# A change to a kernel

A Trainium2 kernel in raw Bass. Each change is traced through the code before it is run; then its result is given, and at the end why.

## The inputs

From the reference program:

~~~python
D_MODEL = 1024
BATCH = 1
SEQ = 256
DEPTH = 2
HEAD_DIM = 64
N_Q_HEADS = 8
N_KV_HEADS = 2
GQA_GROUP = N_Q_HEADS // N_KV_HEADS
ATTN_WIDTH = N_Q_HEADS * HEAD_DIM
KV_WIDTH = N_KV_HEADS * HEAD_DIM
WINDOW = 128
BLOCK = 128
CONV_WIDTH = D_MODEL - ATTN_WIDTH
CONV_KERNEL = 31
IN_PROJ_WIDTH = ATTN_WIDTH + 2 * KV_WIDTH + 2 * CONV_WIDTH
D_FF_DENSE = 2816
N_EXPERTS = 8
TOP_K = 2
D_FF_EXPERT = 3584
N_DENSE = (DEPTH + 1) // 2
N_MOE = DEPTH // 2
NORM_EPS = 1e-6
kernel_name = "hybrid_swa_sink_conformer_moe"
_drawn_inputs = setup_inputs
def setup_inputs(seed: int = 0) -> dict:
    key = jax.random.key(seed)
    ks = jax.random.split(key, 24)
    f32 = jnp.float32
    nrm = lambda k, shape, scale: jax.random.normal(k, shape, f32) * scale
    return {
        "x": nrm(ks[0], (BATCH, SEQ, D_MODEL), 1.0),
        "attn_norm_g": 1.0 + nrm(ks[1], (DEPTH, D_MODEL), 0.02),
        "w_in": nrm(ks[2], (DEPTH, D_MODEL, IN_PROJ_WIDTH), D_MODEL ** -0.5),
        "q_norm_g": 1.0 + nrm(ks[3], (DEPTH, HEAD_DIM), 0.02),
        "k_norm_g": 1.0 + nrm(ks[4], (DEPTH, HEAD_DIM), 0.02),
        "sinks": nrm(ks[5], (DEPTH, N_Q_HEADS), 0.5),
        "conv_w": nrm(ks[6], (DEPTH, CONV_KERNEL, CONV_WIDTH), CONV_KERNEL ** -0.5),
        "conv_b": nrm(ks[7], (DEPTH, CONV_WIDTH), 0.02),
        "conv_ln_g": 1.0 + nrm(ks[8], (DEPTH, CONV_WIDTH), 0.02),
        "conv_ln_b": nrm(ks[9], (DEPTH, CONV_WIDTH), 0.02),
        "w_out": nrm(ks[10], (DEPTH, D_MODEL, D_MODEL), D_MODEL ** -0.5),
        "ffn_norm_g": 1.0 + nrm(ks[11], (DEPTH, D_MODEL), 0.02),
        "dense_w_gate": nrm(ks[12], (N_DENSE, D_MODEL, D_FF_DENSE), D_MODEL ** -0.5),
        "dense_w_up": nrm(ks[13], (N_DENSE, D_MODEL, D_FF_DENSE), D_MODEL ** -0.5),
        "dense_w_down": nrm(ks[14], (N_DENSE, D_FF_DENSE, D_MODEL), D_FF_DENSE ** -0.5),
        "w_router": nrm(ks[15], (N_MOE, D_MODEL, N_EXPERTS), D_MODEL ** -0.5),
        "moe_w_gate": nrm(ks[16], (N_MOE, N_EXPERTS, D_MODEL, D_FF_EXPERT), D_MODEL ** -0.5),
        "moe_w_up": nrm(ks[17], (N_MOE, N_EXPERTS, D_MODEL, D_FF_EXPERT), D_MODEL ** -0.5),
        "moe_w_down": nrm(ks[18], (N_MOE, N_EXPERTS, D_FF_EXPERT, D_MODEL), D_FF_EXPERT ** -0.5),
    }
def setup_inputs(seed=0):
    import zlib
    import numpy as np
    out = dict(_drawn_inputs(seed))
    spreads = {}
    factors = {'q_norm_g': 3.058, 'k_norm_g': 5.324, 'sinks': 2.879}
    for name, (base, spread) in spreads.items():
        noise = np.random.default_rng([zlib.crc32(name.encode()), seed]).standard_normal(out[name].shape)
        drawn = base * np.exp(spread * noise) if base else spread * noise
        out[name] = __import__('jax').numpy.asarray(drawn.astype(out[name].dtype))
    for name, factor in factors.items():
        out[name] = (out[name] * factor).astype(out[name].dtype)
    return out
~~~

## The kernel

This version passes the check below. Parts that the changes do not touch are left out, as marked.

~~~python
from contextlib import ExitStack
import concourse.bass as bass
from concourse import mybir
F32 = mybir.dt.float32
F32R = mybir.dt.float32r
I32 = mybir.dt.int32
BF16 = mybir.dt.bfloat16
ALU = mybir.AluOpType
ACT = mybir.ActivationFunctionType
AX = mybir.AxisListType
P = 128
WINDOW = 128
# ... lines 13 to 16 left out
def hybrid_trunk(nc, x, attn_norm_g, w_in, q_norm_g, k_norm_g, sinks, conv_w, conv_b, conv_ln_g,
                 conv_ln_b, w_out, ffn_norm_g, dense_w_gate, dense_w_up, dense_w_down,
                 w_router, moe_w_gate, moe_w_up, moe_w_down, out):
    _, S, D = x.shape
# ... lines 21 to 28 left out
    NE, EFF = moe_w_gate.shape[1], moe_w_gate.shape[3]
    NB = S // P
    KC = D // P
# ... lines 32 to 34 left out
    QUAD = 32
# ... lines 36 to 45 left out
    FRONT_SLOTS = 11
    DG = DFF // 256
    EG = EFF // 512
    S_FRONT = [0, FRONT_SLOTS + 3 * DG]
    S_DENSE = FRONT_SLOTS
    S_MOE = S_FRONT[1] + FRONT_SLOTS
# ... lines 52 to 56 left out
    with ExitStack() as ctx:
# ... lines 58 to 63 left out
        xr = sb("xr", [P, NB, D])
# ... lines 65 to 81 left out
        tri = sb("tri", [P, P], BF16)
        ones_b = sb("ones_b", [P, P], BF16)
        tie8 = sb("tie8", [P, NE, NE])
        pcol = sb("pcol", [P, 3, L, CC])
        taps = sb("taps", [P, L, TG, CC, 4])
        mask = sb("mask", [P, QUAD])
# ... lines 88 to 92 left out
        rstd = sb("rstd", [P, 4, NB])
# ... lines 94 to 99 left out
        wr = sb("wr", [P, KC, QUAD])
        gcols = sb("gcols", [P, 2 * L * KC])
        iota_c = sb("iota_c", [P, P])
# ... lines 103 to 107 left out
        lg = sb("lg", [P, NB, NE])
        cmp_a = sb("cmp_a", [P, NB, NE, NE])
        rank = sb("rank", [P, NB, NE])
        selr = sb("selr", [P, 2, NB, NE])
        sel = sb("sel", [P, NB, NE], BF16)
        possel = sb("possel", [P, NB, NE])
        pos = sb("pos", [P, NB, NE])
        counts = sb("counts", [P, NB + 1, NE])
# ... lines 116 to 138 left out
        ps = ctx.enter_context(nc.psum_tensor("ps", [P, 8, 512], F32))
# ... lines 140 to 173 left out
        onehot = work_b[:, 0:NB * NE * P].rearrange("p (b e c) -> p b e c", b=NB, e=NE)
        hT_plain = work_a[:, 0:KC * S].rearrange("p (k t) -> p k t", k=KC)
        lgT = work_a[:, 2048:2048 + S]
# ... lines 177 to 241 left out
        dve_step = sem("dve_step")
# ... lines 243 to 264 left out
        first_gathered = sem("first_gathered")
        rank_tiles = sem("rank_tiles")
        ranked = sem("ranked")
        routed = sem("routed")
        sel_done = sem("sel_done")
        shifted = sem("shifted")
        zdiff_done = sem("zdiff_done")
        onehot_done = sem("onehot_done")
        over_ready = sem("over_ready")
        z_done = sem("z_done")
        counted = sem("counted")
        gathered = sem("gathered")
        tok_ready = sem("tok_ready")
        h_stored = sem("h_stored")
        lgT_ready = sem("lgT_ready")
        summed = sem("summed")
        counts_copied = sem("counts_copied")
# ... lines 282 to 322 left out
        def first_rows(k):
            return ps[:, ((2, 3), (6, 5))[k // 4][k % 2], k % 4 // 2 * P:(k % 4 // 2 + 1) * P]
# ... lines 325 to 349 left out
        def _(sp):
# ... lines 351 to 437 left out
            for n, (hf, t) in enumerate(((0, 0), (0, 1), (1, 0), (1, 1))):
                sp.wait_ge(combined, 5 + n)
                sp.dma_start(out_v[:, t, hf * 512:(hf + 1) * 512], xr[:, t, hf * 512:(hf + 1) * 512]).then_inc(out_stored, 16)
            sp.wait_ge(out_stored, 16 * 2 * NB)
        @block.gpsimd
        def _(pool):
            pool.sem_inc(y_free, 1)
# ... lines 445 to 448 left out
            pool.memset(tri[:, :], 1.0).then_inc(pool_consts, 1)
            pool.memset(tri8[:, :, :], 1.0).then_inc(pool_consts, 1)
            pool.iota(iota_c[:, :].bitcast(I32), pattern=[[1, P]], base=1, channel_multiplier=0).then_inc(pool_consts, 1)
# ... lines 452 to 458 left out
            pool.tensor_copy(iota_c[:, :], iota_c[:, :].bitcast(I32)).then_inc(pool_consts, 1)
# ... lines 460 to 474 left out
            def conv(l):
# ... lines 476 to 480 left out
                for c in range(CC):
                    if c == 3:
                        pool.wait_ge(qk_ss_done, 2 * l + 1)
                    pool.tensor_tensor(wconv[c], mask[:, :].unsqueeze(1).unsqueeze(1).to_broadcast([P, TG, 4, QUAD]),
                                       taps[:, l, :, c, :].unsqueeze(3).to_broadcast([P, TG, 4, QUAD]), ALU.mult).then_inc(wconv_built, 1)
# ... lines 486 to 492 left out
            def link(ins):
                steps[0] += 1
                ins.then_inc(place_step, 1)
                pool.wait_ge(place_step, steps[0])
# ... lines 497 to 500 left out
            def list_tokens():
# ... lines 502 to 506 left out
                pool.tensor_tensor(zt[:, :], zt[:, :], rstd[:, 3, :], ALU.mult).then_inc(zdiff_done, 1)
                pool.wait_ge(counts_copied, 1)
# ... lines 509 to 522 left out
            def place():
# ... lines 524 to 543 left out
                for b in range(NB):
                    pool.tensor_scalar(onehot[:, b, NE - 1], iota_c[:, :], possel[:, b, NE - 1:NE], None, ALU.is_equal).then_inc(last_onehot, 1)
# ... lines 546 to 552 left out
            pool.memset(ones_b[:, :], 1.0).then_inc(rank_tiles, 1)
            pool.tensor_scalar(tie8[:, :, :], tri8[:, :, :], -(2.0 ** -126), None, ALU.mult).then_inc(rank_tiles, 1)
            pool.wait_ge(sinks_loaded, 16 * 3)
            pool.wait_ge(gain_ready, 1)
            pool.tensor_tensor(wr[:, :, 0:NE], wr[:, :, 0:NE], gcols[:, GAIN[3]:GAIN[3] + KC].unsqueeze(2).to_broadcast([P, KC, NE]), ALU.mult).then_inc(router_scaled, 1)
# ... lines 558 to 571 left out
            for b in range(NB):
                pool.wait_ge(x_added, 10 + 2 * b)
                pool.dma_start(h_dram[b * P:(b + 1) * P, 0:D], xr[:, b, :]).then_inc(h_stored, 16)
# ... lines 575 to 579 left out
            def fetch(e):
                pool.wait_ge(gathered, 2 * e)
                pool.indirect_dma_start(out=fetched_rows, out_offset=None, in_=h_dram[:, :],
                                        in_offset=bass.IndirectOffsetOnAxis(ap=slot_tok[:, e:e + 1], axis=0)).then_inc(rows_read, 16)
            def store(m, copied):
# ... lines 585 to 587 left out
                pool.sem_inc(y_free, 1)
# ... lines 589 to 600 left out
            pool.sem_inc(y_free, 1)
            pool.wait_ge(gathered, 2 * NE)
# ... lines 603 to 605 left out
        def _(act):
            def high(s, i=None, per=0):
                act.wait_ge(landed[s % RAW_RING], at(i, per // RAW_RING * 16, 16 * (s // RAW_RING + 1)))
                if s >= PART_RING:
                    act.wait_ge(w_used, at(i, per, s - PART_RING + 1))
                act.activation(w_part[0][:, s % PART_RING, :], raw[:, s % RAW_RING, :], ACT.Copy).then_inc(w_high_done, 1)
            def turned_high(q, ks):
                for k in ks:
# ... lines 614 to 616 left out
                    act.activation(hT[0][:, k, :], turned(k), ACT.Copy,
                                   scale=gcols[:, GAIN[q] + k:GAIN[q] + k + 1]).then_inc(hT_high_done, 1)
            def opening():
                act.wait_ge(x_loaded[0], 16)
                act.activation(h_td[:, 0, :], xr[:, 0, :], ACT.Square, accum_out=ss[:, 0, 0:1]).then_inc(sq_done, 1)
# ... lines 622 to 624 left out
                for n in range(2):
                    part = slice(n * SLOT // 4, (n + 1) * SLOT // 4)
                    act.activation(w_part[0][:, 0, part], raw[:, 0, part], ACT.Copy).then_inc(half_high_done, 1)
                turned_high(0, range(2, KC // 2))
                act.wait_ge(landed[0], 16)
                act.activation(w_part[0][:, 0, SLOT // 2:SLOT], raw[:, 0, SLOT // 2:SLOT], ACT.Copy).then_inc(w_high_done, 1)
                turned_high(0, range(KC // 2, KC))
                act.wait_ge(landed[1], 16)
                act.activation(w_part[0][:, 1, 0:SLOT // 2], raw[:, 1, 0:SLOT // 2], ACT.Copy).then_inc(half_high_done, 1)
                act.activation(w_part[0][:, 1, SLOT // 2:SLOT], raw[:, 1, SLOT // 2:SLOT], ACT.Copy).then_inc(w_high_done, 1)
                act.wait_ge(x_loaded[1], 16)
                act.activation(h_td[:, 1, :], xr[:, 1, :], ACT.Square, accum_out=ss[:, 0, 1:2]).then_inc(sq_done, 1)
# ... lines 637 to 639 left out
            def norm(q, slots, split=True):
                done = 2 + 4 * (q - 1)
                act.wait_ge(x_added, 4 * (q - 1) + 2)
                act.activation(h_td[:, 0, :], xr[:, 0, :], ACT.Square, accum_out=ss[:, q, 0:1]).then_inc(sq_done, 1)
                act.wait_ge(sq_done, done + 1)
                act.activation(rms[:, q, 0:1], ss[:, q, 0:1], ACT.Sqrt, scale=1.0 / D, bias=eps_t[:, :]).then_inc(rms_done, 1)
                if split:
                    turned_high(q, range(KC // 2))
                if not split:
                    for j in range(2):
                        act.wait_ge(h_turned, KC // 2 * q + j + 1)
                        act.activation(hT_plain[:, j:4:2, :], ps[:, j, :].rearrange("p (k t) -> p k t", k=2), ACT.Copy).then_inc(hT_plain_done, 1)
                    for j in range(2):
                        act.activation(hT_plain[:, 4 + j:8:2, 0:P], late_turned(j)[:, :, 0:P], ACT.Copy).then_inc(hT_plain_done, 1)
# ... lines 654 to 663 stand in the diff
                    turned_high(q, range(KC // 2, KC))
                act.wait_ge(x_added, 4 * (q - 1) + 4)
                act.activation(h_td[:, 1, D // 2:D], xr[:, 1, D // 2:D], ACT.Square, accum_out=ss_half[:, q, 1:2]).then_inc(sq_done, 1)
                act.wait_ge(sq_done, done + 4)
                act.activation(rms[:, q, 1:2], ss_half[:, q, 1:2], ACT.Sqrt, scale=1.0 / D, bias=ss_half[:, q, 0:1]).then_inc(rms_done, 1)
                for slot in slots:
                    high(slot)
            def copy_rstd(q):
                act.wait_ge(rstd_spread, q + 1)
                act.activation(row_rstd, ps[:, 7 if q == 1 else 2, 0:S], ACT.Copy).then_inc(rstd_copied, 1)
# ... lines 674 to 677 left out
            def load_table(function):
                tables[0] += 1
                act.activation(warm[:, tables[0] - 1:tables[0]], eps_t[:, :], function)
            def front(l):
                b = S_FRONT[l]
                if l == 0:
                    opening()
                    high(2)
                else:
                    load_table(ACT.Sqrt)
                    norm(2, (b + 2,))
                load_table(ACT.Sigmoid)
                high(b + 3)
# ... lines 691 to 695 left out
                high(b + 4)
                load_table(ACT.Sqrt)
                high(b + 5)
                high(b + 6)
                act.wait_ge(w_used, b + Q_SLOT + 2)
                act.wait_ge(glu_done, 2 * l + 1)
                for t in range(NB):
                    act.activation(q_sq[:, t, :], ps[:, t, :], ACT.Square, scale=rstd[:, 2 * l, t:t + 1]).then_inc(qk_sq_done, 1)
                high(b + 7)
                act.wait_ge(w_used, b + KV_SLOT + 1)
                kv = ps[:, 2, :].rearrange("p (b n) -> p b n", b=NB)
                for t in range(NB):
                    act.activation(k_sq[:, t, :], kv[:, t, 0:KVW], ACT.Square, scale=rstd[:, 2 * l, t:t + 1]).then_inc(qk_sq_done, 1)
                for t in range(NB):
                    act.activation(v_sb[:, t, :], kv[:, t, KVW:2 * KVW], ACT.Copy, scale=rstd[:, 2 * l, t:t + 1]).then_inc(v_done, 1)
                act.wait_ge(qk_ss_done, 2 * l + 2)
                act.activation(qkr[:, :], qkss[:, :], ACT.Sqrt, scale=1.0 / HD, bias=eps_t[:, :]).then_inc(qk_rms_done, 1)
                high(b + 8)
                load_table(ACT.Sigmoid)
                act.wait_ge(qk_turned, 2 * l + 1)
                act.activation(kT[:, :, :], ps[:, 3, :].rearrange("p (g t) -> p g t", g=NKV), ACT.Copy, scale=qkg[:, 1, l:l + 1]).then_inc(qkT_done, 1)
                act.wait_ge(qk_turned, 2 * l + 2)
                act.activation(qT[:, :, :], ps[:, 0:2, :].rearrange("p a (j t) -> p (a j) t", j=2), ACT.Copy, scale=qkg[:, 0, l:l + 1]).then_inc(qkT_done, 1)
# ... lines 719 to 730 left out
                def turn_copied(m):
                    act.wait_ge(p_turned, 3 * l + m + 1)
                    bank = PROB_BANK[m]
                    act.activation(pT[:, m, :, :], ps[:, bank:bank + 2, :].rearrange("p a (h q) -> p (a h) q", h=4), ACT.Copy).then_inc(pT_done, 1)
                def attended(t):
                    act.wait_ge(pv_done, NB * l + t + 1)
                    act.activation(cat[0][:, 0:HP, t * P:(t + 1) * P], ps[:, 0, :].rearrange("p (j q) -> p j q", j=HP), ACT.Copy).then_inc(cat_high_done, 1)
# ... lines 738 to 755 left out
                for c in range(CC):
                    act.activation(cacc[:, c, :], cacc[:, c, :], ACT.Silu, scale=pcol[:, 1, l, c:c + 1],
                                   bias=pcol[:, 2, l, c:c + 1]).then_inc(silu_c, 1)
                    if c % 2:
                        act.wait_ge(silu_c, CC * l + c + 1)
                        act.activation(cat[0][:, CC + c - 1:CC + c + 1, :], cacc[:, c - 1:c + 1, :], ACT.Copy).then_inc(cat_high_done, 1)
                high(b + 10)
                load_table(ACT.Sqrt)
            def gather_high(i, per, e):
                for j in range(2):
                    act.wait_ge(gathered, at(i, 2 * per, 2 * e + j + 1))
                    act.activation(xg[0][:, 4 * j:4 * j + 4, e % 2, :], ps[:, (3, 6)[j], :].rearrange("p (k c) -> p k c", k=4), ACT.Copy).then_inc(xg_high_done, 1)
            def act_copy(n, k, i, per_n):
                act.wait_ge(act_turned, at(i, per_n, n + k + 1))
                act.activation(act_part[0][:, k % 2, :], ps[:, 2, :], ACT.Copy).then_inc(act_high_done, 1)
            def expert_steps(s, n, e, experts, following, i, pers):
                per_s, per_n, per_e = pers
                for k in range(experts * EG):
# ... lines 774 to 780 left out
                    if not last:
                        high(t + 3, i, per_s)
# ... lines 783 to 786 left out
                        high(t + 4, i, per_s)
                        high(t + 5, i, per_s)
                        if k % EG == GATHER_AT and (k // EG + 1 < experts or following):
                            gather_high(i, per_e, e + k // EG + 1)
                        high(t + 6, i, per_s)
                        if i is None and k == experts * EG - 2:
                            act_copy(n, k + 1, i, per_n)
                        high(t + 7, i, per_s)
                    if i is None and k == LAST_STEP:
                        act.wait_ge(slot_turned, 1)
                        act.activation(slot_of[:, :, :], ps[:, 3, 0:NB * P].rearrange("p (b t) -> p b t", b=NB), ACT.Copy).then_inc(slot_copied, 1)
                    if i is None and last:
                        for hf in range(2):
                            act.wait_ge(y_half, hf + 1)
                            act.activation(y_part[0][:, hf * 512:(hf + 1) * 512], ps[:, 4 + hf, :], ACT.Copy).then_inc(y_high_done, 1)
                    elif k % EG == EG - 1:
# ... lines 803 to 805 left out
                        act.activation(y_sb, ps[:, 4:6, :].rearrange("p a n -> p (a n)"), ACT.Copy).then_inc(y_copied, 1)
# ... lines 807 to 809 left out
            act.sem_inc(y_copied, 1)
            load_table(ACT.Sqrt)
            front(0)
            b = S_DENSE
            high(b)
            high(b + 1)
# ... lines 816 to 819 left out
            high(b + 3)
            act.wait_ge(prod_done, 1)
            act.activation(act_part[0][:, 0, :], prod_t, ACT.Copy).then_inc(act_high_done, 1)
            high(b + 4)
            for f in range(DG - 1):
                u = f % 2
                t = b + 2 + 3 * f
                high(t + 3)
                act.wait_ge(dense_scaled, f + 2)
                act.activation(silu_t, silu_t, ACT.Silu).then_inc(silu_done, 1)
                high(t + 4)
                act.wait_ge(prod_done, f + 2)
                act.activation(act_part[0][:, 1 - u, :], prod_t, ACT.Copy).then_inc(act_high_done, 1)
                high(t + 5)
            front(1)
            for j in range(2):
# ... lines 836 to 842 stand in the diff
                    act.wait_ge(first_low_done, k - 1)
# ... lines 844 to 853 stand in the diff
            high(S_MOE + 5)
            expert_steps(S_MOE + 4, 0, 0, NE, False, None, (0, 0, 0))
            def one_pass(e, m):
                for j in range(3):
                    high(S_OVER + j, m, OVER)
                gather_high(m, 1, NE)
                high(S_OVER + 3, m, OVER)
                act.wait_ge(w_used, at(m, OVER, S_OVER + 2))
                act.activation(silu_t, ps[:, 0, :], ACT.Silu).then_inc(silu_done, 1)
                high(S_OVER + 4, m, OVER)
                high(S_OVER + 5, m, OVER)
# ... lines 865 to 867 left out
        def _(dve):
            steps = [0]
            def link(ins):
                steps[0] += 1
                ins.then_inc(dve_step, 1)
                dve.wait_ge(dve_step, steps[0])
            def low(s, i=None, per=0):
                dve.wait_ge(w_high_done, at(i, per, s + 1))
                r, q = s % RAW_RING, s % PART_RING
                dve.tensor_tensor(w_part[1][:, q, :], raw[:, r, :], w_part[0][:, q, :], ALU.subtract).then_inc(w_low_done, 1)
            def low_half(s, n):
                dve.wait_ge(w_high_done, s + 1)
                part = slice(n * SLOT // 2, (n + 1) * SLOT // 2)
                dve.tensor_tensor(w_part[1][:, s % PART_RING, part], raw[:, s % RAW_RING, part], w_part[0][:, s % PART_RING, part],
                                  ALU.subtract).then_inc((second_half_low, w_low_done)[n], 1)
            def turned_low(q, ks):
                for k in ks:
                    dve.wait_ge(hT_high_done, KC * q + k + 1)
                    dve.scalar_tensor_tensor(out=hT[1][:, k, :], in0=turned(k), scalar=gcols[:, GAIN[q] + k:GAIN[q] + k + 1],
                                             in1=hT[0][:, k, :], op0=ALU.mult, op1=ALU.subtract).then_inc(hT_low_done, 1)
            def spread(q):
                for b in range(NB):
                    dve.wait_ge(rms_done, 2 * q + b + 1)
                    link(dve.reciprocal(rstd[:, q, b:b + 1], rms[:, q, b:b + 1]))
                    dve.tensor_scalar(diag[:, b, :], ident[:, :], rstd[:, q, b:b + 1], None, ALU.mult).then_inc(diag_done, 1)
            def by_row_rstd(out_, in_):
                return dve.tensor_tensor(out_, in_, row_rstd.unsqueeze(1).to_broadcast([P, 2, S]), ALU.mult)
            HALVES = [(b, slice(h * D // 2, (h + 1) * D // 2)) for b in range(NB) for h in range(2)]
            def add_rows(q, n):
# ... lines 897 to 899 left out
                else:
                    dve.wait_ge(w_used, (S_DENSE, S_FRONT[1], S_MOE)[q - 1])
                y = ps[:, 4 + 2 * b:6 + 2 * b, :].rearrange("p a n -> p (a n)")[:, cols]
                if q == 2:
                    dve.scalar_tensor_tensor(out=xr[:, b, cols], in0=y, scalar=rstd[:, 1, b:b + 1], in1=xr[:, b, cols],
                                             op0=ALU.mult, op1=ALU.add).then_inc(x_added, 1)
                else:
                    dve.tensor_tensor(xr[:, b, cols], xr[:, b, cols], y, ALU.add).then_inc(x_added, 1)
            def opening():
# ... lines 909 to 911 left out
                for n in range(2):
                    part = slice(n * SLOT // 4, (n + 1) * SLOT // 4)
                    dve.wait_ge(half_high_done, n + 1)
                    dve.tensor_tensor(w_part[1][:, 0, part], raw[:, 0, part], w_part[0][:, 0, part], ALU.subtract).then_inc(half_low_done, 1)
                turned_low(0, range(2, KC // 2))
                dve.wait_ge(w_high_done, 1)
                dve.tensor_tensor(w_part[1][:, 0, SLOT // 2:SLOT], raw[:, 0, SLOT // 2:SLOT], w_part[0][:, 0, SLOT // 2:SLOT], ALU.subtract).then_inc(w_low_done, 1)
                turned_low(0, range(KC // 2, KC))
                dve.wait_ge(half_high_done, 3)
                dve.tensor_tensor(w_part[1][:, 1, 0:SLOT // 2], raw[:, 1, 0:SLOT // 2], w_part[0][:, 1, 0:SLOT // 2], ALU.subtract).then_inc(second_half_low, 1)
# ... lines 922 to 933 left out
            def norm_for_routing():
# ... lines 935 to 939 left out
                dve.tensor_copy(hT_plain[:, 5:8:2, P:S], late_turned(1)[:, :, P:S]).then_inc(hT_plain_done, 1)
# ... lines 941 to 951 left out
            def bias_and_max(l, t):
# ... lines 953 to 956 left out
                for h in range(NH):
                    m = head_place(h)
                    raw_s = ps[:, T1_BANK[m // per_bank] if t else 2 + m // per_bank, m % per_bank * n:(m % per_bank + 1) * n]
                    dve.scalar_tensor_tensor(out=scores[t][:, h, 0:n], in0=ndist[:, 2 * P - n:2 * P], scalar=2.0 ** (-8.0 * (h + 1) / NH),
                                             in1=raw_s, op0=ALU.mult, op1=ALU.add).then_inc(biased, 1)
# ... lines 962 to 965 left out
            def normalise(l, t):
# ... lines 967 to 969 left out
                dve.tensor_tensor(scores[t][:, :, 0:n], scores[t][:, :, 0:n],
                                  pinv[:, t, :].unsqueeze(2).to_broadcast([P, NH, n]), ALU.mult).then_inc(probs_done, 1)
            def front(l):
# ... lines 973 to 1007 left out
                dve.tensor_reduce(qkss_b[:, :, 0:NH], q_sq.rearrange("p b (h d) -> p b h d", d=HD), AX.X, ALU.add).then_inc(qk_ss_done, 1)
                low(b + 7)
                dve.wait_ge(qk_sq_done, 4 * l + 4)
                dve.tensor_reduce(qkss_b[:, :, NH:], k_sq.rearrange("p b (h d) -> p b h d", d=HD), AX.X, ALU.add).then_inc(qk_ss_done, 1)
                dve.wait_ge(qk_rms_done, l + 1)
                link(dve.reciprocal(qkr[:, :], qkr[:, :]))
                link(dve.tensor_tensor(qkr_b, qkr_b, rstd[:, 2 * l, :].unsqueeze(2).to_broadcast([P, NB, NH + NKV]), ALU.mult))
                kr = qkr_b[:, :, NH:].unsqueeze(3).to_broadcast([P, NB, NKV, HD])
# ... lines 1016 to 1018 left out
                dve.tensor_tensor(q_n.rearrange("p b (h d) -> p b h d", d=HD), ps[:, 0:2, :].rearrange("p b (h d) -> p b h d", d=HD),
                                  qkr_b[:, :, 0:NH].unsqueeze(3).to_broadcast([P, NB, NH, HD]), ALU.mult).then_inc(qk_ready, 1)
# ... lines 1021 to 1030 left out
                def attended_low(t):
                    dve.wait_ge(cat_high_done, 4 * l + t + 1)
                    dve.tensor_tensor(cat[1][:, 0:HP, t * P:(t + 1) * P], ps[:, 0, :].rearrange("p (j q) -> p j q", j=HP),
                                      cat[0][:, 0:HP, t * P:(t + 1) * P], ALU.subtract).then_inc(cat_low_done, 1)
                dve.wait_ge(conv_copied, CC * (l + 1))
                dve.tensor_reduce(ln_total[0], cacc[:, :, :].rearrange("p c t -> p t c"), AX.X, ALU.add).then_inc(ln_added, 1)
                attended_low(0)
                dve.wait_ge(ln_sum, 2 * l + 1)
                dve.tensor_tensor(cacc[:, :, :], cacc[:, :, :], ps[:, 1, 0:S].unsqueeze(1).to_broadcast([P, CC, S]), ALU.subtract).then_inc(ln_step, 1)
                dve.wait_ge(ln_sq_done, l + 1)
                dve.tensor_reduce(ln_total[1], ln_sq.rearrange("p c t -> p t c"), AX.X, ALU.add).then_inc(ln_added, 1)
                attended_low(1)
                dve.wait_ge(ln_sd_done, l + 1)
                link(dve.reciprocal(ln_r, ln_sd))
                dve.tensor_tensor(cacc[:, :, :], cacc[:, :, :], ln_r.unsqueeze(1).to_broadcast([P, CC, S]), ALU.mult).then_inc(ln_step, 1)
                for c in range(0, CC, 2):
                    dve.wait_ge(cat_high_done, 4 * l + 3 + c // 2)
# ... lines 1048 to 1076 stand in the diff
                for k in range(KC):
                    dve.wait_ge(first_high_done, k + 1)
                    dve.scalar_tensor_tensor(out=xg[1][:, k, 0, :], in0=first_rows(k), scalar=gcols[:, GAIN[3] + k:GAIN[3] + k + 1],
                                             in1=xg[0][:, k, 0, :], op0=ALU.mult, op1=ALU.subtract).then_inc(first_low_done, 1)
                dve.wait_ge(first_low_done, KC)
                dve.sem_inc(xg_low_done, 2)
            def weigh():
                dve.wait_ge(z_done, 1)
                link(dve.tensor_scalar(den[:, :], zt[:, :], 1.0, None, ALU.add))
                link(dve.reciprocal(top_w[:, 0], den[:, :]))
                link(dve.tensor_tensor(top_w[:, 1], zt[:, :], top_w[:, 0], ALU.mult))
                link(dve.tensor_tensor(last_t[:, :, :], selr[:, :, :, NE - 1], top_w[:, :, :], ALU.mult))
                link(dve.tensor_tensor(last_w[:, :], last_t[:, 0], last_t[:, 1], ALU.add))
            def combine(n, fetched):
# ... lines 1091 to 1094 left out
                dve.scalar_tensor_tensor(out=xr[:, b, :], in0=xrows[:, :], scalar=top_w[:, r, b:b + 1],
                                         in1=xr[:, b, :], op0=ALU.mult, op1=ALU.add).then_inc(combined, 1)
            def gather_low(i, per, e):
                for j in range(2):
                    dve.wait_ge(xg_high_done, at(i, 2 * per, 2 * e + j + 1))
                    dst = xg[1][:, 4 * j:4 * j + 4, e % 2, :]
                    dve.tensor_tensor(dst, ps[:, (3, 6)[j], :].rearrange("p (k c) -> p k c", k=4),
                                      xg[0][:, 4 * j:4 * j + 4, e % 2, :], ALU.subtract).then_inc(xg_low_done, 1)
            def y_low(hf):
                dve.wait_ge(y_high_done, hf + 1)
                dve.tensor_tensor(y_part[1][:, hf * 512:(hf + 1) * 512], ps[:, 4 + hf, :],
                                  y_part[0][:, hf * 512:(hf + 1) * 512], ALU.subtract).then_inc(y_low_done, 1)
            def add_scattered(hf, b):
                dve.wait_ge(scattered, 2 * hf + b + 1)
                dve.scalar_tensor_tensor(out=xr[:, b, hf * 512:(hf + 1) * 512], in0=ps[:, 2 * hf + b, :], scalar=last_w[:, b:b + 1],
                                         in1=xr[:, b, hf * 512:(hf + 1) * 512], op0=ALU.mult, op1=ALU.add).then_inc(combined, 1)
            def act_low(n, k, i, per_n):
                dve.wait_ge(act_high_done, at(i, per_n, DG + n + k + 1))
                dve.tensor_tensor(act_part[1][:, k % 2, :], ps[:, 2, :], act_part[0][:, k % 2, :], ALU.subtract).then_inc(act_low_done, 1)
# ... lines 1114 to 1156 left out
            dve.memset(wr[:, :, :], 0.0).then_inc(dve_consts, 1)
# ... lines 1158 to 1164 left out
            dve.tensor_reduce(mask[:, :], ident[:, :].rearrange("p (j c) -> p c j", c=QUAD), AX.X, ALU.add).then_inc(prm_ready, 1)
# ... lines 1166 to 1177 left out
            dve.tensor_tensor(act_part[1][:, 0, :], prod_t, act_part[0][:, 0, :], ALU.subtract).then_inc(act_low_done, 1)
            low(b + 4)
            for f in range(DG - 1):
# ... lines 1181 to 1187 left out
                dve.wait_ge(act_low_done, f + 1)
                dve.tensor_tensor(prod_t, ps[:, 2 * (1 - u) + 1, :], silu_t, ALU.mult).then_inc(prod_done, 1)
                low(t + 4)
                dve.wait_ge(act_high_done, f + 2)
                dve.tensor_tensor(act_part[1][:, 1 - u, :], prod_t, act_part[0][:, 1 - u, :], ALU.subtract).then_inc(act_low_done, 1)
                if f < DG - 2:
                    low(t + 5)
            front(1)
# ... lines 1196 to 1203 stand in the diff
            dve.wait_ge(w_used, S_MOE + 4)
            dve.wait_ge(silu_done, DG + 1)
            dve.tensor_tensor(prod_t, ps[:, 1, :], silu_t, ALU.mult).then_inc(prod_done, 1)
            expert_steps(S_MOE + 4, 0, 0, NE, False, None, (0, 0, 0))
            def one_pass(e, m):
                dve.tensor_scalar(pos[:, :, :], possel[:, :, :], -float(P), None, ALU.add).then_inc(shifted, 1)
                dve.wait_ge(shifted, m + 1)
                for b in range(NB):
                    dve.tensor_tensor(onehot[:, b], iota_c[:, :].unsqueeze(1).to_broadcast([P, NE, P]),
                                      pos[:, b, :].unsqueeze(2).to_broadcast([P, NE, P]), ALU.is_equal).then_inc(onehot_done, 1)
# ... lines 1214 to 1228 left out
        def _(pe):
            def mm(out_, lhsT, rhs, start, stop=False):
                return pe.matmul(out_, lhsT, rhs, start=start, stop=stop, skip_group_check=True)
            def terms(out_, tokens, tidx, weights, widx, start, stop, weights_move=True):
                for n, (a, w) in enumerate(TERMS):
# ... lines 1234 to 1236 left out
                    last = mm(out_, lhsT, rhs, start and n == 0, stop and n == 2)
# ... lines 1238 to 1245 left out
            def turn(b, ks):
                for j in ks:
                    for bank in range(2):
                        for k in (4 * j + bank, 4 * j + bank + 2):
                            last = pe.transpose(turned(k)[:, b * P:(b + 1) * P], xr[:, b, k * P:(k + 1) * P], ident[:, :])
# ... lines 1251 to 1287 left out
            def front(l):
# ... lines 1289 to 1365 left out
                def attend(t):
                    pe.wait_ge(pT_done, 3 * l + (1, 3)[t])
                    for g in range(NKV):
                        for r in range(2):
                            h0 = g * (NH // NKV) + r
                            o = ps[r * HD:(r + 1) * HD, 0, 2 * g * P:(2 * g + 2) * P]
                            for kb in range(t + 1):
                                last = mm(o, v_sb[:, kb, g * HD:(g + 1) * HD], pT[:, t + kb, h0:h0 + 3:2, :], kb == 0, kb == t)
# ... lines 1374 to 1383 left out
                mm(ps[:, 1, 0:S], mean_w[:, :], ln_total[0], True, True).then_inc(ln_sum, 1)
# ... lines 1385 to 1402 left out
                mm(ps[:, 1, S:2 * S], mean_w[:, :], ln_total[1], True, True).then_inc(ln_sum, 1)
# ... lines 1404 to 1419 left out
            def dense_down(s, u, start, stop):
                w = slot(s, 2)
                a = [t[:, u, :].rearrange("p (f t) -> p f t", f=2) for t in act_part]
                for t, f, hf in order(3 if stop else 0):
                    if stop and (t, f, hf) == (1, 0, 1):
                        turn_early(2)
                    last = terms(ps[:, 4 + 2 * t + hf, :], a, (slice(None), f, slice(t * P, (t + 1) * P)), w, (slice(None), f, slice(hf * 512, (hf + 1) * 512)),
                                 start and f == 0, stop and f == 1)
# ... lines 1428 to 1442 stand in the diff
                        for b in range(NB):
                            last = mm(ps[:, (3, 6)[j], k * P:(k + 1) * P], h_td[:, b, (4 * j + k) * P:(4 * j + k + 1) * P],
                                      onehot[:, b, e_reg, :], k == 0 and b == 0, b == 1)
                    last.then_inc(gathered, 1)
            def turn_rows(i, per, e):
                pe.wait_ge(rows_scaled, at(i, per, e))
                for j in range(2):
                    for k in range(4):
                        last = pe.transpose(ps[:, (3, 6)[j], k * P:(k + 1) * P], xrows[:, (4 * j + k) * P:(4 * j + k + 1) * P], ident[:, :])
                    last.then_inc(gathered, 1)
# ... lines 1453 to 1466 left out
            def down_and_scatter(t, a):
                def scatter(hf, b, part):
                    return mm(ps[:, 2 * hf + b, :], slot_of[:, b, :], y_part[part][:, hf * 512:(hf + 1) * 512], part == 0, part == 1)
# ... lines 1470 to 1490 left out
                pe.sem_inc(w_used, 2)
                pe.sem_inc(y_copied, 1)
# ... lines 1493 to 1532 left out
            def idle(n):
                for _ in range(n):
                    mm(ps[:, 7, 0:2 * P], ones[:, :], ones[:, :].unsqueeze(1).to_broadcast([P, 2, P]), True, True)
# ... lines 1536 to 1549 left out
            for f in range(DG - 1):
                dense_gate_up(b + 2 + 3 * f, 1 - f % 2)
                pe.wait_ge(act_low_done, f + 1)
                if f == 0:
                    pe.wait_ge(rstd_copied, 2)
                    for bank in range(4, 8):
                        mm(ps[:, bank, 0:P], zero_r[:, :], zero_r[:, :], True)
# ... lines 1557 to 1560 left out
            def fill(n, bank):
                for _ in range(n):
                    mm(ps[:, bank, :], zero_r[:, :], w_part[0][:, S_MOE % PART_RING, 0:512], True, True)
            def router(i, rows):
                for g in range(4):
                    last = mm(ps[QUAD * g:QUAD * (g + 1), 4, 0:rows], wr[:, 4 * i + g, :], hT_plain[:, 4 * i + g, 0:rows], i == 0, i == 1)
                return last
            pe.wait_ge(router_scaled, 1)
            pe.wait_ge(w_low_done, S_MOE + 1)
# ... lines 1570 to 1596 stand in the diff
            pe.wait_ge(prod_done, DG + 1)
            turn_act()
            gate_up(S_MOE + 4, 0, None, 0, ms=(1,))
            expert_steps(S_MOE + 4, 0, 0, NE, False, None, (0, 0, 0))
            def one_pass(e, m):
                pe.wait_ge(combined, 8)
                pe.wait_ge(onehot_done, at(m, 2, 4))
                gather(m, 1, NE, e)
# ... lines 1605 to 1628 left out
~~~

## The check

Each version is built for the chip and then run in the instruction-level simulator with its race detector on. The run must end, and the outputs must be finite and agree with the reference within bounds. A version can fail by a data race, a semaphore race, a deadlock, NaN or inf, wrong values, a read of memory that it has not written, or a refusal by the build. The simulator fills memory that was never written with NaN and refuses most reads of bytes that still belong to an earlier tile. The race detector takes semaphore waits and drains, with what follows from them, as order. Queue order serves between TensorE's matmuls and transposes, except in the row-tile case below; on another engine it does not order a compute instruction's write after an earlier compute instruction's read, whatever the distance. It also counts as data races, when nothing orders them, two engines on one PSUM bank and 32-partition quadrant, reads included; two matmuls from different row tiles of one tiling mode into one bank and quadrant; and two Pool instructions in which different Q7 cores both read or both write the same 16 partitions, the cores being counted from each operand's start partition. A wait on an engine's compute instruction covers its earlier compute instructions. Most reads of SBUF or PSUM bytes last written under another tensor's name are refused, padding included.

## Change 1, to the kernel above

~~~diff
--- before.py
+++ after.py
@@ -654,10 +654,10 @@
                 act.wait_ge(x_added, 4 * (q - 1) + 3)
                 act.activation(h_td[:, 1, 0:D // 2], xr[:, 1, 0:D // 2], ACT.Square, accum_out=ss[:, q, 1:2]).then_inc(sq_done, 1)
                 if not split:
+                    act.wait_ge(routed, 1)
+                    act.activation(lgT, ps[:, 4, 0:S], ACT.Copy).then_inc(lgT_ready, 1)
                     act.wait_ge(h_turned, KC // 2 * q + 3)
                     act.activation(hT_plain[:, 4:8:2, P:S], late_turned(0)[:, :, P:S], ACT.Copy).then_inc(hT_plain_done, 1)
-                    act.wait_ge(routed, 1)
-                    act.activation(lgT, ps[:, 4, 0:S], ACT.Copy).then_inc(lgT_ready, 1)
                 act.wait_ge(sq_done, done + 2)
                 act.activation(ss_half[:, q, 0:1], ss[:, q, 1:2], ACT.Identity, scale=1.0 / D, bias=eps_t[:, :]).then_inc(sq_done, 1)
                 if split:
@@ -836,7 +836,6 @@
                 high(S_MOE + j)
             norm(3, (), split=False)
             high(S_MOE + 2)
-            load_table(ACT.Exp)
             for k in range(KC):
                 act.wait_ge(first_gathered, 2 * (k // 4) + k % 2 + 1)
                 if k % 4 > 1:
@@ -844,10 +843,11 @@
                 act.activation(xg[0][:, k, 0, :], first_rows(k), ACT.Copy, scale=gcols[:, GAIN[3] + k:GAIN[3] + k + 1]).then_inc(first_high_done, 1)
             act.wait_ge(first_high_done, KC)
             act.sem_inc(xg_high_done, 2)
+            high(S_MOE + 3)
+            load_table(ACT.Exp)
             act.wait_ge(zdiff_done, 1)
             act.activation(zt[:, :], zt[:, :], ACT.Exp).then_inc(z_done, 1)
             load_table(ACT.Silu)
-            high(S_MOE + 3)
             act.wait_ge(w_used, S_MOE + 2)
             act.activation(silu_t, ps[:, 0, :], ACT.Silu).then_inc(silu_done, 1)
             high(S_MOE + 4)
@@ -1048,29 +1048,37 @@
                     dve.tensor_tensor(cat[1][:, CC + c:CC + c + 2, :], cacc[:, c:c + 2, :], cat[0][:, CC + c:CC + c + 2, :], ALU.subtract).then_inc(cat_low_done, 1)
                 low(b + 10)
             def route():
-                dve.wait_ge(summed, 1)
+                def read_logits(b):
+                    dve.wait_ge(summed, b + 1)
+                    link(dve.tensor_copy(lg[:, b, :], ps[:, 5, b * NE:(b + 1) * NE]))
+                def rank_block(b):
+                    mine = lg[:, b, :].unsqueeze(2).to_broadcast([P, NE, NE])
+                    other = lg[:, b, :].unsqueeze(1).to_broadcast([P, NE, NE])
+                    link(dve.tensor_tensor(cmp_a[:, b], other, mine, ALU.subtract))
+                    link(dve.tensor_tensor(cmp_a[:, b], cmp_a[:, b], tie8[:, :, :], ALU.is_gt))
+                    link(dve.tensor_reduce(rank[:, b, :], cmp_a[:, b], AX.X, ALU.add))
+                    dve.tensor_scalar(sel[:, b, :], rank[:, b, :], 2.0, None, ALU.is_lt).then_inc(sel_done, 1)
+                def place_block(b):
+                    dve.wait_ge(counted, b + 1)
+                    dve.wait_ge(sel_done, b + 1)
+                    link(dve.scalar_tensor_tensor(out=possel[:, b, :], in0=ps[:, 4, b * NE:(b + 1) * NE], scalar=1.0,
+                                                  in1=sel[:, b, :], op0=ALU.add, op1=ALU.mult))
+                    dve.scalar_tensor_tensor(out=onehot[:, b, 0], in0=iota_c[:, :], scalar=possel[:, b, 0:1],
+                                             in1=rstd[:, 3, b:b + 1].to_broadcast([P, P]), op0=ALU.is_equal, op1=ALU.mult).then_inc(onehot_done, 1)
                 dve.wait_ge(rank_tiles, 2)
-                link(dve.tensor_copy(lg[:, :, :], ps[:, 5, 0:NB * NE].rearrange("p (b e) -> p b e", b=NB)))
-                mine = lg[:, :, :].unsqueeze(3).to_broadcast([P, NB, NE, NE])
-                other = lg[:, :, :].unsqueeze(2).to_broadcast([P, NB, NE, NE])
-                link(dve.tensor_tensor(cmp_a[:, :, :, :], other, mine, ALU.subtract))
-                link(dve.tensor_tensor(cmp_a[:, :, :, :], cmp_a[:, :, :, :], tie8[:, :, :].unsqueeze(1).to_broadcast([P, NB, NE, NE]), ALU.is_gt))
-                link(dve.tensor_reduce(rank[:, :, :], cmp_a[:, :, :, :], AX.X, ALU.add))
-                dve.tensor_scalar(sel[:, :, :], rank[:, :, :], 2.0, None, ALU.is_lt).then_inc(sel_done, 1)
+                read_logits(0)
+                rank_block(0)
+                read_logits(1)
+                place_block(0)
+                rank_block(1)
                 dve.wait_ge(rms_done, 8)
                 link(dve.reciprocal(rstd[:, 3, 1:2], rms[:, 3, 1:2]))
-                dve.wait_ge(counted, 1)
-                dve.wait_ge(sel_done, 1)
-                link(dve.scalar_tensor_tensor(out=possel[:, :, :], in0=ps[:, 4, 0:NB * NE].rearrange("p (b e) -> p b e", b=NB), scalar=1.0,
-                                              in1=sel[:, :, :], op0=ALU.add, op1=ALU.mult))
-                for b in range(NB):
-                    dve.scalar_tensor_tensor(out=onehot[:, b, 0], in0=iota_c[:, :], scalar=possel[:, b, 0:1],
-                                             in1=rstd[:, 3, b:b + 1].to_broadcast([P, P]), op0=ALU.is_equal, op1=ALU.mult).then_inc(onehot_done, 1)
+                place_block(1)
                 for r in range(2):
                     link(dve.tensor_scalar(selr[:, r], rank[:, :, :], float(r), None, ALU.is_equal))
                 dve.sem_inc(ranked, 1)
                 dve.tensor_copy(row_factor[:, :, :], rstd[:, 3, :].unsqueeze(2).to_broadcast([P, NB, 8])).then_inc(rstd_done, 1)
-                dve.wait_ge(counted, 2)
+                dve.wait_ge(counted, 3)
                 dve.tensor_copy(counts[:, 0:NB, :], ps[:, 4, 0:NB * NE].rearrange("p (b e) -> p b e", b=NB))
                 dve.tensor_copy(counts[:, NB, :], ps[:, 7, 0:NE]).then_inc(counts_copied, 1)
             def first_low():
@@ -1196,8 +1204,8 @@
             low(S_MOE)
             norm_for_routing()
             route()
+            first_low()
             low(S_MOE + 2)
-            first_low()
             low(S_MOE + 3)
             low(S_MOE + 4)
             low(S_MOE + 5)
@@ -1428,15 +1436,13 @@
                     if stop and f == 1 and (t, hf) != (1, 1):
                         last.then_inc(half_projected, 1)
                 last.then_inc(w_used, 1)
-            def gather_first():
-                for n in range(4):
-                    for b in range(NB):
-                        if n == 0:
-                            pe.wait_ge(onehot_done, b + 1)
-                        for k in (4 * (n // 2) + n % 2, 4 * (n // 2) + n % 2 + 2):
-                            last = mm(first_rows(k), xr[:, b, k * P:(k + 1) * P], onehot[:, b, 0, :], k % 4 < 2 and b == 0, b == 1)
-                    last.then_inc(first_gathered, 1)
-                pe.sem_inc(gathered, 2)
+            def gather_first(b, ns):
+                pe.wait_ge(onehot_done, b + 1)
+                for n in ns:
+                    for k in (4 * (n // 2) + n % 2, 4 * (n // 2) + n % 2 + 2):
+                        last = mm(first_rows(k), xr[:, b, k * P:(k + 1) * P], onehot[:, b, 0, :], k % 4 < 2 and b == 0, b == 1)
+                    if b == NB - 1:
+                        last.then_inc(first_gathered, 1)
             def gather(i, per, e, e_reg):
                 for j in range(2):
                     for k in range(4):
@@ -1570,27 +1576,29 @@
             pe.wait_ge(hT_plain_done, 2)
             router(0, S)
             pe.wait_ge(hT_plain_done, 4)
+            router(1, P).then_inc(routed, 1)
             turn_rest(3)
-            router(1, P).then_inc(routed, 1)
-            fill(1, 7)
+            pe.wait_ge(lgT_ready, 1)
+            mm(ps[:, 5, 0:NE], lgT[:, 0:P], mask[:, 0:NE], True, True).then_inc(summed, 1)
+            mm(ps[:, 5, NE:2 * NE], lgT[:, P:S], mask[:, 0:NE], False)
             pe.wait_ge(hT_plain_done, 6)
             for k in range(4, KC):
-                mm(ps[:, 5, NE:2 * NE], hT_plain[:, k, P:S], wr[:, k, 0:NE], k == 4)
-            pe.wait_ge(lgT_ready, 1)
-            for t in range(NB):
-                last = mm(ps[:, 5, t * NE:(t + 1) * NE], lgT[:, t * P:(t + 1) * P], mask[:, 0:NE], False, True)
+                last = mm(ps[:, 5, NE:2 * NE], hT_plain[:, k, P:S], wr[:, k, 0:NE], False, k == KC - 1)
             last.then_inc(summed, 1)
-            fill(5, 7)
             pe.wait_ge(pool_consts, 12)
             pe.wait_ge(rank_tiles, 1)
             pe.wait_ge(sel_done, 1)
-            mm(ps[:, 4, 0:NE], tri[:, :], sel[:, 0, :], True, True)
+            mm(ps[:, 4, 0:NE], tri[:, :], sel[:, 0, :], True, True).then_inc(counted, 1)
+            fill(3, 7)
+            gather_first(0, range(2))
+            pe.wait_ge(sel_done, 2)
             mm(ps[:, 4, NE:2 * NE], tri[:, :], sel[:, 1, :], False)
             mm(ps[:, 4, NE:2 * NE], ones_b[:, :], sel[:, 0, :], False, True).then_inc(counted, 1)
             mm(ps[:, 7, 0:NE], ones_b[:, :], sel[:, 0, :], True)
             mm(ps[:, 7, 0:NE], ones_b[:, :], sel[:, 1, :], False, True).then_inc(counted, 1)
-            fill(2, 0)
-            gather_first()
+            gather_first(0, range(2, 4))
+            gather_first(1, range(4))
+            pe.sem_inc(gathered, 2)
             gate_up(S_MOE, 0, None, 0, arriving=True)
             pe.wait_ge(silu_done, DG + 1)
             gate_up(S_MOE + 4, 0, None, 0, ms=(0,))
~~~

### Trace

1. Hunks in order.
 - ACT `norm`, not-split branch: the `routed` wait and the `lgT` copy (bank 4 to `lgT`) move before the `h_turned` wait and the last `hT_plain` copy.
 - ACT tail: `load_table(ACT.Exp)` moves after the `first_high` loop; `high(S_MOE + 3)` moves ahead of the `zdiff_done` wait.
 - DVE `route`: split per block; touches `lg`, `cmp_a`, `rank`, `sel`, `possel`, `onehot[:, b, 0]`, banks 4 and 5; `summed` is waited at 1 and 2, `sel_done` at 1 and 2, `counted` at 1, 2, 3.
 - DVE order: `first_low()` before `low(S_MOE + 2)`.
 - PE `gather_first(b, ns)`: waits per block, increments `first_gathered` only for b = 1; banks 2, 3, 6, 5.
 - PE routing: `router(1)` before `turn_rest(3)`; logits in bank 5 in a new order; `counted` three times; `fill` changed.

2. ACT order against PE. PE: wait `hT_plain_done` 4, `router(1, P)` raises `routed`, `turn_rest(3)`, wait `lgT_ready` 1. ACT: four `hT_plain` copies, the square, wait `routed`, copy `lgT`, then wait `h_turned` at KC//2*3+3 = 15, which `turn_rest` raises. `turn_rest` waits (body left out) presumably on `x_added`, and nothing printed ties it to `lgT`. So no cycle: `routed` comes before the turns, `lgT_ready` needs only `routed`. DVE's `hT_plain` copy of `late_turned(1)` needs the turns too, which come before PE's `lgT_ready` wait. This closes.

3. Does `router(1, P)` cover all columns? `router(0, S)` writes 256 columns with start; `router(1, P)` adds k = 4..7 over token columns 0..127. The second block's k = 4..7 come from the bank 5 matmuls on `hT_plain[:, k, P:S]`. `lgT` columns P..S hold only k = 0..3, so the total is whole. Rows 8..31 of each quadrant group use `wr` with memset zeros in columns 8..31. Sound.

4. Bank 5 flags. First matmul: `mm(ps[:, 5, 0:NE], lgT[:, 0:P], mask[:, 0:NE], True, True)`, start clears the bank's bits, writes columns 0..7. Second: columns 8..15 with start False: bits clear, overwrite. Then four more add to 8..15. The clear hits all four quadrants since M = 128. Values right. The old order started with k == 4 on columns 8..15 and added the rest; the sums agree to rounding.

5. Bank 5 concurrency. `.then_inc(summed, 1)` is on the first matmul; PE goes straight on with `mm(ps[:, 5, NE:2 * NE], lgT[:, P:S], ...)`, a write to bank 5, all quadrants, and after `hT_plain_done` 6 four more. DVE meanwhile: `dve.wait_ge(summed, b + 1)` with b = 0, then `tensor_copy(lg[:, 0, :], ps[:, 5, 0:NE])`. That read of bank 5 is ordered after the first matmul only. Is anything between it and the second matmul? PE waits on nothing between these two lines. Is there a DVE step that PE must await before the four matmuls? `hT_plain_done` 6 counts ACT's four copies, ACT's fifth and DVE's one in `norm_for_routing`, which precedes `route()`. None follows the read. So PE's writes to bank 5 in columns 8..15 and DVE's read of columns 0..7 stand unordered in one bank and all four quadrants. The PSUM page of the Trainium skill says any two different engines on one bank and 32-partition quadrant collide, disjoint columns included, and the check counts it.

6. Could an order arise by another path? DVE reaches `read_logits(0)` after `wait_ge(rank_tiles, 2)`, raised by Pool on constants; that wait does not order the read after the later matmuls. For the read to come after them, DVE would have to wait `summed` 2, which comes with `read_logits(1)` later. For the matmuls to come after the read, PE would have to wait `dve_step` or `sel_done`; `sel_done` 1 comes after them. Hence the pair is unordered on every schedule of the semaphores. The second matmul directly follows the first in PE's queue, while DVE's read must start after a semaphore; the last of the four matmuls is gated by `hT_plain_done` 6, which needs ACT's copy after `lgT_ready`, so the windows are apt to overlap as well.

7. Bank 4, to compare. `counted` 1 on `tri` with `sel[:, 0]` into columns 0..7; DVE `place_block(0)` waits `counted` 1 and `sel_done` 1 and reads bank 4 columns 0..7. PE's next bank 4 write waits `sel_done` 2, from `rank_block(1)`, which follows `place_block(0)`'s linked possel step on DVE. Ordered: the possel step is awaited through `dve_step` before `rank_block(1)`. The bank 4 pair is guarded, while bank 5 lacks such a guard.

8. Deadlock check over that chain: DVE `read_logits(1)` waits `summed` 2; PE issues it before waiting `sel_done` 1. `place_block(0)` waits `counted` 1, for which PE needs `sel_done` 1, already raised. `gather_first(0, range(2))` waits `onehot_done` 1, raised in `place_block(0)`. `sel_done` 2 from `rank_block(1)`. `place_block(1)` waits `counted` 2. Then `counted` 3 precedes the second gather. `gather_first(1)` waits `onehot_done` 2. No cycle.

9. Gather flags. `gather_first(0, range(2))` writes k = 0, 2 (bank 2), then 1, 3 (bank 3). `first_rows(0)` starts with True in bank 2; `first_rows(2)` takes False in the other columns, overwrite. Block 1 adds. n = 2, 3 write banks 6 and 5. Bank 5 held the logits, read by DVE `read_logits(1)` before `rank_block(1)`, awaited by `sel_done` 2. Banks 2 and 3 may hold `late_turned` data, whose banks are in left-out lines; their readers precede `hT_plain_done` 6, which PE awaits. Bank 6 waits likewise on left-out lines.

10. The rest. `zt` work on Pool waits `ranked`, and its lines are partly left out. `place_block(0)` reads `rstd[:, 3, 0:1]`; its reciprocal presumably stands in left-out `norm_for_routing`, as `route` only ever computed block 1's. `iota_c` is read by DVE with no printed Pool wait of its own, but `counted` follows PE's `pool_consts` 12. `high(S_MOE + 3)` before `zdiff_done` needs `w_used` only if its ring demands; DVE's `low(S_MOE + 2)` now follows `first_low`, whose `first_high_done` does not depend on it. `gate_up(S_MOE)` needs `low(S_MOE + 3)` at most, after `first_low`. No cycle shows.

11. Weighing: values and waits otherwise look sound. The fault met first, in program order and on every schedule, is DVE's read of bank 5 columns 0..7 after `summed` 1 beside PE's unguarded matmuls into bank 5 columns 8..15. The forecast is a data race by PSUM bank conflict.

Verdict before the run: it fails with a data race (chance of passing: 6 in 100).

### Result

The version failed with a data race.

~~~text
PsumBankConflict: PSUM bank conflict (core 0): DVE READ(ps) and the earlier PE WRITE(ps) both use PSUM bank 5, partitions 0-31, and nothing orders them: the earlier instruction is PE instruction #2576 and engine DVE is only synchronized with PE instructions through #2571.
Prior Instruction I-8453 :  PE Matmult out=[dt.float32@ps_set+2568:[[4096, 128], [1, 8]]] in=[dt.float32@wr_set+224:[[256, 128], [1, 8]], dt.float32@work_a_set+1920:[[3072, 128], [1, 128]]] start_tensor_calc=False stop_tensor_calc=True tile_size=(128, 128) tile_position=(0, 0)  update:S[summed]++1
Current Instruction I-4296 : DVE TensorCopy wait:S[summed]>=1 out=[dt.float32@lg_set:[[16, 128], [1, 8]]] in=[dt.float32@ps_set+2560:[[4096, 128], [1, 8]]]  update:S[dve_step]++1
~~~

## Trying a fix

Step 5 found this fault. PE #2576, writing `ps_set+2568`, is the k = 7 logits matmul; #2571 is the block 0 matmul whose `summed` releases I-4296, DVE's copy from `ps_set+2560`. This repair is to hold PE's block 1 matmuls until that copy completes, without delaying DVE's ranking until `summed` reaches 2.

~~~diff
--- before.py
+++ after.py
@@ -279,4 +279,5 @@
         lgT_ready = sem("lgT_ready")
         summed = sem("summed")
+        logits_read = sem("logits_read")
         counts_copied = sem("counts_copied")
         place_step = sem("place_step")
@@ -1068,4 +1069,5 @@
                 dve.wait_ge(rank_tiles, 2)
                 read_logits(0)
+                dve.sem_inc(logits_read, 1)
                 rank_block(0)
                 read_logits(1)
@@ -1581,4 +1583,5 @@
             pe.wait_ge(lgT_ready, 1)
             mm(ps[:, 5, 0:NE], lgT[:, 0:P], mask[:, 0:NE], True, True).then_inc(summed, 1)
+            pe.wait_ge(logits_read, 1)
             mm(ps[:, 5, NE:2 * NE], lgT[:, P:S], mask[:, 0:NE], False)
             pe.wait_ge(hT_plain_done, 6)
~~~

`link` awaits the copy's completion before `logits_read` rises, so all five later matmuls into bank 5 follow the read. DVE needs only `summed` 1 and `rank_tiles` 2, both raised without this wait, so no cycle appears. `read_logits(1)` is already shielded from the gather by `sel_done` 2. The risks left are one more semaphore, the banks behind `late_turned`, and waits in left-out Pool or DVE lines that the first fault may have hidden. Chance of passing: 80 in 100.

The patched version passed the check.

The run confirms that ordering PE's five block 1 matmuls after DVE's copy removes the conflict and that no other fault shows in the simulator; the patched version was not run on a chip. The patch cures the fault. It gives up PE's overlap of those five matmuls with the copy and keeps the per-block ranking. Issuing the `lgT[:, P:S]` matmul first, with the start flag, would leave four behind the wait; that form was not run.

## Why change 1 failed

The deciding rule is in the PSUM page of the Trainium skill and in the check: two engines on one bank and quadrant need an order, even at disjoint columns. Before the change `summed` was raised once, on the last logit matmul into the bank, so the read followed them all.

By the PSUM page a chip does not arbitrate: overlapping accesses raise `PSUM_COLLISION` and the read can return wrong data. The overlap itself was not run on a chip.

The trace in hindsight. Step 5 decided the case. Step 6 rightly ruled out another ordering path, and step 7 rightly told bank 4, guarded by `sel_done` 2, from bank 5.

Step 10's "`zt` work on Pool waits `ranked`" is unsupported, since no printed Pool line waits on it. Guesses resting on left-out lines are step 2 on what `turn_rest` waits for and raises, step 9 on the earlier readers of banks 2, 3 and 6, and step 10 on the first `rstd` reciprocal and on what `gate_up(S_MOE)` needs.

The failing run had reached PE #2576, which stands behind the wait for `hT_plain_done` 6, so the turns of step 2 had completed without a cycle; it settled none of the other guesses. The patched version passed with those lines unchanged, so no fault showed there in its run, though that does not prove each guess.

To carry over. When a semaphore increment moves from the last to an earlier matmul into a PSUM bank so that a reader can start sooner, check whether later matmuls still write that bank and quadrant with no wait on the reader, whatever their columns.
